# A change to a kernel

A Trainium2 kernel in Tile for eight cores. Each change is traced through the code before it is run; then its result is given, and at the end why.

## The inputs

From the reference program:

~~~python
D_MODEL = 1024
BATCH = 1
SEQ = 256
DEPTH = 1
CONV_DIM = 512
CONV_WIDTH = 31
CONV_GROUPS = 8
N_HEADS = 8
HEAD_DIM = 64
ATTN_DIM = N_HEADS * HEAD_DIM
Q_BLOCK = 128
N_EXPERTS = 64
TOP_K = 8
N_GROUPS = 8
TOPK_GROUPS = 4
EXPERT_DIM = 256
SHARED_DIM = 256
ROUTED_SCALE = 2.5
TOKEN_CHUNK_MAX = 1024
EPS = 1e-6
OFF_CONV = 0
OFF_Q = OFF_CONV + 2 * CONV_DIM
OFF_K = OFF_Q + ATTN_DIM
OFF_V = OFF_K + ATTN_DIM
OFF_F = OFF_V + ATTN_DIM
OFF_GC = OFF_F + N_HEADS
OFF_GA = OFF_GC + D_MODEL
IN_COLS = OFF_GA + D_MODEL
kernel_name = "hybrid_conformer_fox_moe_block"
_drawn_inputs = setup_float32
def setup_float32(seed: int = 0) -> dict:
    key = jax.random.key(0)
    ks = jax.random.split(key, 24)
    L, D = DEPTH, D_MODEL
    f32 = jnp.float32
    def nrm(k, shape, scale):
        return jax.random.normal(k, shape, f32) * scale
    return {
        "x": nrm(ks[0], (BATCH, SEQ, D), 1.0),
        "c": nrm(ks[1], (BATCH, D), 1.0),
        "w_ada": nrm(ks[2], (L, D, 6 * D), 0.1 * D ** -0.5),
        "b_ada": nrm(ks[3], (L, 6 * D), 0.02),
        "norm1_g": 1.0 + nrm(ks[4], (L, D), 0.02),
        "w_in": nrm(ks[5], (L, D, IN_COLS), D ** -0.5),
        "w_dw": nrm(ks[6], (L, CONV_WIDTH, CONV_DIM), CONV_WIDTH ** -0.5),
        "b_dw": nrm(ks[7], (L, CONV_DIM), 0.02),
        "conv_gn_g": 1.0 + nrm(ks[8], (L, CONV_DIM), 0.02),
        "conv_gn_b": nrm(ks[9], (L, CONV_DIM), 0.02),
        "w_conv_out": nrm(ks[10], (L, CONV_DIM, D), CONV_DIM ** -0.5),
        "q_norm_g": 1.0 + nrm(ks[11], (L, HEAD_DIM), 0.02),
        "k_norm_g": 1.0 + nrm(ks[12], (L, HEAD_DIM), 0.02),
        "b_forget": 2.0 + nrm(ks[13], (L, N_HEADS), 0.1),
        "w_attn_out": nrm(ks[14], (L, ATTN_DIM, D), ATTN_DIM ** -0.5),
        "w_out": nrm(ks[15], (L, D, D), D ** -0.5),
        "norm2_g": 1.0 + nrm(ks[16], (L, D), 0.02),
        "w_router": nrm(ks[17], (L, D, N_EXPERTS), D ** -0.5),
        "router_bias": nrm(ks[18], (L, N_EXPERTS), 0.01),
        "w_experts_gate_up": nrm(ks[19], (L, N_EXPERTS, D, 2 * EXPERT_DIM), D ** -0.5),
        "w_experts_down": nrm(ks[20], (L, N_EXPERTS, EXPERT_DIM, D), EXPERT_DIM ** -0.5),
        "w_shared_gate_up": nrm(ks[21], (L, D, 2 * SHARED_DIM), D ** -0.5),
        "w_shared_down": nrm(ks[22], (L, SHARED_DIM, D), SHARED_DIM ** -0.5),
    }
def setup_float32(seed=0):
    import zlib
    import numpy as np
    out = dict(_drawn_inputs(seed))
    spreads = {}
    factors = {'b_ada': 3.036,
     'norm1_g': 8.0,
     'w_dw': 2.863,
     'b_dw': 8.0,
     'conv_gn_g': 8.0,
     'conv_gn_b': 8.0,
     'q_norm_g': 8.0,
     'k_norm_g': 8.0,
     'b_forget': 8.0,
     'w_attn_out': 3.801,
     'norm2_g': 8.0,
     'router_bias': 6.606}
    for name, (base, spread) in spreads.items():
        noise = np.random.default_rng([zlib.crc32(name.encode()), seed]).standard_normal(out[name].shape)
        drawn = base * np.exp(spread * noise) if base else spread * noise
        out[name] = __import__('jax').numpy.asarray(drawn.astype(out[name].dtype))
    for name, factor in factors.items():
        out[name] = (out[name] * factor).astype(out[name].dtype)
    return out
def setup_inputs():
    return {k: jnp.asarray(v).astype(jnp.bfloat16) for k, v in setup_float32(0).items()}
~~~

## The kernel

This version passes the check below. Parts that the changes do not touch are left out, as marked.

~~~python
from concourse import bass, mybir
FP = mybir.dt.float32
BF = mybir.dt.bfloat16
AF = mybir.ActivationFunctionType
OP = mybir.AluOpType
AX = mybir.AxisListType
D = 1024
T = 256
KT = 8
OFF_Q, OFF_K, OFF_V, OFF_F, OFF_GC, OFF_GA = 1024, 1536, 2048, 2560, 2568, 3592
GROUPS = [list(range(8))]
EPS = 1e-6
def input_shard_spec():
    ax = ("core_a", "core_b", "hbm")
    return {
        "w_ada": (None, None, ax),
        "w_experts_gate_up": (None, ax, None, None),
        "w_experts_down": (None, ax, None, None),
    }
def kernel(tc, ins, outs):
    nc = tc.nc
    V, S, G, PE, SY = nc.vector, nc.scalar, nc.gpsimd, nc.tensor, nc.sync
# ... lines 23 to 25 left out
    with ExitStack() as st:
# ... lines 27 to 30 left out
        r3 = st.enter_context(tc.sbuf_pool(name="r3", bufs=1))
        xch = st.enter_context(tc.sbuf_pool(name="xch", bufs=1))
        S.preload_act_table_set("natural_log_exp_and_others")
        cvec = cst.tile([8, 128], BF, name="cvec")
        SY.dma_start(out=cvec[:], in_=ins["c"][0, :].rearrange("(r p) -> r p", p=128))
        xin = r1.tile([128, 2, D], BF, name="xin", offset=21536)
        vec = cst.tile([64, 128], BF, name="vec")
        for t in range(2):
            SY.dma_start(out=xin[:, t], in_=ins["x"][0, t * 128 : (t + 1) * 128, :])
        wada = r1.tile([128, KT, 768], BF, name="wada", offset=0)
# ... lines 41 to 46 left out
        dw = cst.tile([31, 2, 64], BF, name="dw")
        bdw = cst.tile([1, 64], BF, name="bdw")
        gnv = cst.tile([128, 2], BF, name="gnv")
        qkg = cst.tile([64, 2], BF, name="qkg")
        bfg = cst.tile([128, 1], BF, name="bfg")
        xown = cst.tile([32, D], BF, name="xown")
        win = r1.tile([128, KT, 193], BF, name="win", offset=12288)
        win2 = r1.tile([128, KT, 384], BF, name="win2", offset=15392)
# ... lines 55 to 60 left out
        def load_win(i):
            pos, off, n = sections[i]
            dst = win[:, :, pos : pos + n] if i < 4 else win2[:, :, pos - 193 : pos - 193 + n]
            SY.dma_start(out=dst, in_=winv[:, :, bass.ds(pid * n + off, n)])
        for i in range(4):
            load_win(i)
        modl = xch.tile([128, 6], FP, name="modl")
        moda = xch.tile([128, 8, 6], FP, name="moda")
        gc_s, ga_s = [xch.tile([128, 8, 32], FP, name=f"g{i}_s") for i in "ca"]
        gc_r, ga_r = [xch.tile([128, 8, 32], FP, name=f"g{i}_r") for i in "ca"]
        u_s = xch.tile([128, 8, 64], BF, name="u_s")
        u_r = xch.tile([128, 8, 64], BF, name="u_r")
        o_s = xch.tile([128, 8, 64], BF, name="o_s")
        o_r = xch.tile([128, 8, 64], BF, name="o_r")
        h_s = xch.tile([128, 256], BF, name="h_s")
        h_r = xch.tile([128, 8, 256], BF, name="h_r")
        cw_s = xch.tile([64, 32], BF, name="cw_s")
        cw_r = xch.tile([8, 8, 32], BF, name="cw_r")
        parts = ((0, 4), (4, 6), (6, 8))
        y_r = [xch.tile([128, 8, 32 * (b - a)], BF, name=f"y_r{i}") for i, (a, b) in enumerate(parts)]
        f_s = [xch.tile([32, 128 * (b - a)], BF, name=f"f_s{i}") for i, (a, b) in enumerate(parts)]
        f_all = xch.tile([128, 8, 256], BF, name="f_all")
# ... lines 83 to 89 left out
        )
        def send(i, dst, src, **kw):
            inc = cc.remote_dma_broadcast_einops(dst, src, remote_sem=cc.sems[i], **kw)
            cc.wait_inc(cc.sems[i], inc, acquire=[dst])
        def rsqrt(dst, src, scale, n, pool):
            p = src.shape[0]
            ln = pool.tile([p, n], FP, name="ln", bufs=2)
            S.activation(ln[:], src, AF.Ln, bias=eps[:p], scale=scale)
            S.activation(dst, ln[:], AF.Exp, scale=-0.5)
        w1 = st.enter_context(tc.sbuf_pool(name="w1", bufs=1))
        p1 = st.enter_context(tc.psum_pool(name="p1", bufs=1))
        def ps(shape, dt=FP):
            return p1.tile(shape, dt, name="ps", bufs=8)
        idf = cst.tile([128, 128], FP, name="idf")
        G.memset(idf[:], 0.0)
        G.affine_select(out=idf[:], in_=idf[:], compare_op=OP.not_equal, fill=1.0, base=0, pattern=[[-1, 128]], channel_multiplier=1)
        idb = cst.tile([128, 128], BF, name="idb")
        V.tensor_copy(idb[:], idf[:])
        onf = cst.tile([128, 128], FP, name="onf")
        G.memset(onf[:], 1.0)
        onb = cst.tile([2, 128], BF, name="onb")
        G.memset(onb[:], 1.0)
        eps = cst.tile([128, 1], FP, name="eps")
        G.memset(eps[:], EPS)
        ntri = cst.tile([128, 256], BF, name="ntri")
        G.memset(ntri[:], -1.0)
        G.affine_select(out=ntri[:], in_=ntri[:], compare_op=OP.is_ge, fill=0.0, base=0, pattern=[[1, 256]], channel_multiplier=-1)
        msk = cst.tile([128, 128], BF, name="msk")
        G.memset(msk[:], 0.0)
        G.affine_select(out=msk[:], in_=msk[:], compare_op=OP.is_ge, fill=-1e30, base=0, pattern=[[-1, 128]], channel_multiplier=1)
        us = cst.tile([128, 286], BF, name="us")
        G.memset(us[:, 0:30], 0.0)
        st.enter_context(tc.manual_schedule())
        zz = cst.tile([128, 512], BF, name="zz")
# ... lines 124 to 126 left out
        G.dma_start(out=xown[:], in_=ins["x"][0, bass.ds(pid * 32, 32), :])
        def warm(n):
            w_ = ps([128, 512])
            for _ in range(n):
                PE.matmul(w_[:], lhsT=zz[:, 0:128], rhs=zz[:], start=True, stop=True)
        def gate(ap):
            G.memset(ap, 0.0)
        cps = ps([128, 8], BF)
        PE.transpose(cps[:], cvec[:], idb[:8, :8])
        cT = w1.tile([128, 8], FP, name="cT")
        V.tensor_copy(cT[:], cps[:])
        ec = w1.tile([128, 8], FP, name="ec")
        S.activation(ec[:], cT[:], AF.Exp, scale=-1.0)
        V.tensor_scalar(out=ec[:], in0=ec[:], scalar1=1.0, scalar2=None, op0=OP.add)
        V.reciprocal(ec[:], ec[:])
        sc = w1.tile([128, 8], FP, name="sc")
        V.tensor_tensor(out=sc[:], in0=cT[:], in1=ec[:], op=OP.mult)
        schl = w1.tile([128, 8, 2], BF, name="schl")
        V.tensor_copy(schl[:, :, 0], sc[:])
        V.tensor_tensor(out=schl[:, :, 1], in0=sc[:], in1=schl[:, :, 0], op=OP.subtract)
        ssx = w1.tile([128, 2], FP, name="ssx")
        xnT = r2.tile([128, KT, T], FP, name="xnT", offset=0)
        sqx = r2.tile([128, 2, D], FP, name="sqx", offset=8192)
# ... lines 150 to 154 left out
        V.scalar_tensor_tensor(out=sqx[:, 1, :], in0=xin[:, 1, :], scalar=1.0, in1=xin[:, 1, :], op0=OP.mult, op1=OP.mult, accum_out=ssx[:, 1:2])
        rsx = w1.tile([128, 2], FP, name="rsx")
        rsqrt(rsx[:], ssx[:], 1.0 / D, 2, w1)
        rsxb = w1.tile([128, 2, 128], FP, name="eg")
        V.tensor_copy(rsxb[:], rsx[:].unsqueeze(2).to_broadcast([128, 2, 128]))
        mps = ps([128, 6, 2])
        def modulate(k0):
            for k in range(k0, k0 + 2):
                for i in range(6):
                    PE.matmul(mps[:, i, :], lhsT=wada[:, k, i * 128 : (i + 1) * 128], rhs=schl[:, k, :], start=(k == 0 and i == 0), stop=(k == KT - 1), skip_group_check=True)
# ... lines 165 to 172 left out
        rbs = w1.tile([128, T], FP, name="u32")
        S.copy(rbs[:], rbp[:])
        def normed(k2):
            V.tensor_tensor(out=xnT[:, 2 * k2 : 2 * k2 + 2, :], in0=xT[k2 // 2][:, 2 * (k2 % 2) : 2 * (k2 % 2) + 2, :], in1=rbs[:].unsqueeze(1).to_broadcast([128, 2, T]), op=OP.mult)
# ... lines 177 to 181 left out
        V.tensor_reduce(out=modl[:], in_=mps[:], axis=AX.X, op=OP.add)
# ... lines 183 to 193 left out
        wc = r3.tile([128, 4, D], BF, name="wc", offset=0)
# ... lines 195 to 198 left out
        wa = r3.tile([128, 4, D], BF, name="wa", offset=8192)
        SY.dma_start(out=wa[:], in_=ins["w_attn_out"][0].rearrange("(r p) n -> p r n", p=128))
        wo = r3.tile([128, KT, D], BF, name="wo", offset=16384)
        for i in range(2):
            SY.dma_start(out=wo[:, 4 * i : 4 * i + 4], in_=ins["w_out"][0].rearrange("(k p) n -> p k n", p=128)[:, 4 * i : 4 * i + 4])
        wr = cst.tile([128, KT, 64], BF, name="wr")
        SY.dma_start(out=wr[:], in_=ins["w_router"][0].rearrange("(k p) n -> p k n", p=128))
        rb = cst.tile([32, 64], BF, name="rb")
        SY.dma_start(out=rb[:], in_=ins["router_bias"][0:1, :].partition_broadcast(32))
        wsg = wts.tile([128, KT, 512], BF, name="wsg")
        wsgv = ins["w_shared_gate_up"][0].rearrange("(k p) n -> p k n", p=128)
        wsd = wts.tile([128, 2, D], BF, name="wsd")
        wg, wd = [None] * 8, [None] * 8
        late_g = {5: (r2, 0), 6: (r1, 0), 7: (r1, 8192)}
        late_d = {4: (r2, 12288), 5: (r2, 8192), 6: (r1, 16384), 7: (r1, 20480)}
        def load_half(e, i):
            SY.dma_start(out=wd[e][:, i], in_=ins["w_experts_down"][0, e, i * 128 : i * 128 + 128, :])
        def load_expert(e, which, gated=False, halves=False):
            late = (late_g, late_d)[which]
            shape = ([128, KT, 512], [128, 2, D])[which]
            nm = f"w{'gd'[which]}{e}"
            if e in late:
                a = late[e][0].tile(shape, BF, name=nm, offset=late[e][1])
            else:
                a = wts.tile(shape, BF, name=nm)
            if gated:
                gate(a[0:1, 0, 0:1])
            src = ins[("w_experts_gate_up", "w_experts_down")[which]][0, e]
            (wg, wd)[which][e] = a
            if not halves:
                SY.dma_start(out=a[:], in_=src.rearrange("(k p) n -> p k n", p=128))
# ... lines 230 to 232 left out
        vT = cst.tile([128, 64], FP, name="vT")
        V.tensor_copy(vT[:], vps[:])
        id2 = w1.tile([128, 64], FP, name="id2")
        V.tensor_tensor(out=id2[:], in0=idf[:, 0:64], in1=idf[:, 64:128], op=OP.add)
        dg = w1.tile([128, 32, 64], BF, name="dg")
        mod = cst.tile([128, 48], FP, name="mod")
        V.tensor_tensor(out=mod[:], in0=moda[:].rearrange("p r f -> p (r f)"), in1=vT[:, 0:48], op=OP.add)
        a1 = cst.tile([128, 8], FP, name="a1")
        V.scalar_tensor_tensor(out=a1[:], in0=mod[:, 8:16], scalar=1.0, in1=vT[:, 48:56], op0=OP.add, op1=OP.mult)
        shl = w1.tile([128, 8, 2], BF, name="shl")
        V.tensor_copy(shl[:, :, 0], mod[:, 0:8])
        V.tensor_tensor(out=shl[:, :, 1], in0=mod[:, 0:8], in1=shl[:, :, 0], op=OP.subtract)
        swp = ps([2, 193])
        hh = r2.tile([128, KT, T], BF, name="hh", offset=8192)
        hl = r2.tile([128, KT, T], BF, name="hl", offset=12288)
# ... lines 248 to 254 left out
        def projq(k):
            for t in range(2):
                for j, hx in enumerate((hh, hl)):
                    PE.matmul(q_[:, t, :], lhsT=hx[:, k, t * 128 : (t + 1) * 128], rhs=win[:, k, 0:193], start=(k == 0 and j == 0 and t == 0), stop=False, skip_group_check=True)
        def projT(p_, c0, ks):
            for k in ks:
                for j, hx in enumerate((hh, hl)):
                    PE.matmul(p_[:], lhsT=win2[:, k, c0 - 193 : c0 - 65], rhs=hx[:, k, :], start=(k == 0 and j == 0), stop=(k == KT - 1 and j == 1))
        ag, gc, ga = ps([128, T]), ps([128, T]), ps([128, T])
        bps0, bps = ps([128, 1, 2]), ps([128, 2, 2])
        def bias(i):
            for k in range(KT):
                PE.matmul(bps[:, i - 1, :] if i else bps0[:, 0, :], lhsT=win2[:, k, 128 * i : 128 * i + 128], rhs=shl[:, k, :], start=(k == 0), stop=(k == KT - 1))
# ... lines 268 to 277 left out
        wdw = w1.tile([128, 31], FP, name="wdw")
        V.tensor_copy(wdw[:], wtp[:])
        G.tensor_tensor(out=dg[:, 0:31], in0=id2[:].unsqueeze(1).to_broadcast([128, 31, 64]), in1=wdw[:].unsqueeze(2).to_broadcast([128, 31, 64]), op=OP.mult)
        sws = w1.tile([2, 2, 193], BF, name="sws")
        S.copy(sws[:, 0, :], swp[:])
        V.tensor_tensor(out=sws[:, 1, :], in0=swp[:], in1=sws[:, 0, :], op=OP.subtract)
# ... lines 284 to 287 left out
        xoT = cst.tile([128, KT, 32], FP, name="xoT")
        S.copy(xoT[:], xo_ps[:])
        projT(ag, 193, range(8))
        sqj = w1.tile([128, 2, 128], FP, name="sqj")
        S.activation(sqj[:], q_[:, :, 0:128], AF.Square)
        bia3 = w1.tile([128, 3], FP, name="bia3")
        V.tensor_reduce(out=bia3[:, 0:1], in_=bps0[:], axis=AX.X, op=OP.add)
        nbia = w1.tile([128, 1], FP, name="nbia")
        V.tensor_scalar(out=nbia[:], in0=bia3[:, 0:1], scalar1=-1.0, scalar2=None, op0=OP.mult)
        bf32 = w1.tile([128, 1], FP, name="bf32")
        V.tensor_copy(bf32[:], bfg[:])
        fl = w1.tile([128, 2], FP, name="fl")
        V.tensor_scalar(out=fl[:], in0=q_[:, :, 192], scalar1=bf32[:], scalar2=None, op0=OP.add)
        fa = w1.tile([128, 2], FP, name="fa")
        V.scalar_tensor_tensor(out=fa[:], in0=fl[:], scalar=-1.0, in1=fl[:], op0=OP.mult, op1=OP.min)
        ssq = w1.tile([128, 4], FP, name="ssq")
        V.tensor_reduce(out=ssq[:], in_=sqj[:].rearrange("p t (j d) -> p (t j) d", j=2), axis=AX.X, op=OP.add)
        fe = w1.tile([128, 2], FP, name="fe")
        S.activation(fe[:], fa[:], AF.Exp)
        S.activation(fe[:], fe[:], AF.Ln, bias=onf[:, 0:1])
        rsq = w1.tile([128, 4], FP, name="rsq")
        rsqrt(rsq[:], ssq[:], 1.0 / 64, 4, w1)
        lf = w1.tile([128, 2], FP, name="lf")
        V.scalar_tensor_tensor(out=lf[:], in0=fl[:], scalar=0.0, in1=fe[:], op0=OP.min, op1=OP.subtract)
        qkn = w1.tile([128, 2, 2, 64], FP, name="qkn")
        V.tensor_tensor(out=qkn[:], in0=q_[:, :, 0:128].rearrange("p t (j d) -> p t j d", j=2), in1=rsq[:].rearrange("p (t j) -> p t j", t=2).unsqueeze(3).to_broadcast([128, 2, 2, 64]), op=OP.mult)
        gqk = w1.tile([64, 2], FP, name="gqk")
        V.tensor_copy(gqk[:], qkg[:])
        gg = w1.tile([64, 1], FP, name="gg")
        V.scalar_tensor_tensor(out=gg[:], in0=gqk[:, 0:1], scalar=0.125, in1=gqk[:, 1:2], op0=OP.mult, op1=OP.mult)
        eg = w1.tile([64, T], FP, name="eg")
        S.activation(eg[:], ag[64:128, :], AF.Exp, bias=nbia[64:128, :], scale=-1.0)
        lfl = w1.tile([128, 2, 2], BF, name="lfl")
        V.tensor_copy(lfl[:, :, 0], lf[:])
        V.tensor_tensor(out=lfl[:, :, 1], in0=lf[:], in1=lfl[:, :, 0], op=OP.subtract)
        lfb = w1.tile([128, 2, 2, 128], BF, name="lfb")
# ... lines 324 to 330 left out
        qkh = w1.tile([64, 2, T], BF, name="qkh")
        qkl = w1.tile([64, 2, T], BF, name="qkl")
        V.tensor_scalar(out=eg[:], in0=eg[:], scalar1=1e18, scalar2=None, op0=OP.min)
# ... lines 334 to 337 left out
        V.scalar_tensor_tensor(out=qkl[:, 0, :], in0=qkT[:, 0, :], scalar=gg[:], in1=qkh[:, 0, :], op0=OP.mult, op1=OP.subtract)
        u32 = w1.tile([64, T], FP, name="u32")
        V.scalar_tensor_tensor(out=u32[:], in0=ag[0:64, :], scalar=bia3[0:64, 0:1], in1=eg[:], op0=OP.add, op1=OP.mult)
        V.tensor_tensor(out=qkl[:, 1, :], in0=qkT[:, 1, :], in1=qkh[:, 1, :], op=OP.subtract)
        S.copy(us[0:64, 30:], u32[:])
        V.tensor_tensor(out=us[64:128, 30:], in0=u32[:], in1=us[0:64, 30:], op=OP.subtract)
        vhl = w1.tile([128, 2, 2, 2, 64], BF, name="vhl")
        vb = q_[:, :, 128:192].unsqueeze(2).to_broadcast([128, 2, 2, 64])
        S.copy(vhl[:, :, 0], vb)
        prb = w1.tile([128, 2, T], FP, name="prb")
        mx = w1.tile([128, 2], FP, name="mx")
        sm = w1.tile([128, 2], FP, name="sm")
        ri = w1.tile([128, 2], FP, name="ri")
# ... lines 351 to 369 left out
        mv = w1.tile([128, 2, 2], FP, name="mv")
        rg = w1.tile([128, 2], FP, name="rg")
        cvs = [None, None]
        ey = w1.tile([128, 2, 128], FP, name="ey")
        y32 = w1.tile([128, 2, 128], FP, name="y32")
        def conv(t):
            cv = cvs[t] = ps([128, 64])
            PE.matmul(cv[:], lhsT=onb[0:1, :], rhs=bdw[:], start=True, stop=False)
            for k in range(31):
                PE.matmul(cv[:], lhsT=us[:, t * 128 + k : t * 128 + k + 128], rhs=dg[:, k, :], start=False, stop=(k == 30))
        def norm_stats(t):
            bs = w1.tile([128, 6], FP, name="bs", bufs=2)
            V.bn_stats(out=bs[:], in_=cvs[t][:])
            V.bn_aggr(out=mv[:, t, :], in_=bs[:])
            rsqrt(rg[:, t : t + 1], mv[:, t, 1:2], 1.0, 1, w1)
        def norm_apply(t):
            cn = w1.tile([128, 2, 64], FP, name="cn", bufs=2)
            V.tensor_scalar(out=cn[:], in0=cvs[t][:].unsqueeze(1).to_broadcast([128, 2, 64]), scalar1=mv[:, t, 0:1], scalar2=rg[:, t : t + 1], op0=OP.subtract, op1=OP.mult)
            return cn
        yT = ps([128, 2, 128])
        def turn(t, cn):
            PE.transpose(yT[:, t, :], cn[:].rearrange("p a b -> p (a b)"), idf[:])
        A2A = dict(rearrange="R p S f -> S p R f")
        conv(0)
        gnf = w1.tile([128, 4], FP, name="gnf")
        V.tensor_copy(gnf[:, 0:2], gnv[:])
        V.tensor_scalar(out=gnf[:, 2:4], in0=gnv[:], scalar1=-1.0, scalar2=None, op0=OP.mult)
        V.tensor_tensor(out=vhl[:, :, 1], in0=vb, in1=vhl[:, :, 0], op=OP.subtract)
        conv(1)
        norm_stats(0)
        def normalize(t):
            n = 128 * (t + 1)
            V.reciprocal(ri[:, t : t + 1], sm[:, t : t + 1])
            V.tensor_scalar(out=prb[:, t, :n], in0=prb[:, t, :n], scalar1=ri[:, t : t + 1], scalar2=None, op0=OP.mult)
        def silu_e(t):
            S.activation(ey[:, t], yT[:, t], AF.Exp, bias=gnf[:, 3:4], scale=gnf[:, 2:3])
        def silu_v(t):
            V.tensor_scalar(out=ey[:, t], in0=ey[:, t], scalar1=1e18, scalar2=None, op0=OP.min)
            V.tensor_scalar(out=y32[:, t], in0=yT[:, t], scalar1=gnf[:, 0:1], scalar2=gnf[:, 1:2], op0=OP.mult, op1=OP.add)
        def silu_s(t):
            S.activation(ey[:, t], ey[:, t], AF.Ln, bias=onf[:, 0:1])
            S.activation(ey[:, t], ey[:, t], AF.Exp, scale=-1.0)
        def u_hi(t):
            V.tensor_tensor(out=y32[:, t], in0=y32[:, t], in1=ey[:, t], op=OP.mult)
            S.copy(u_s[:, 4 * t : 4 * t + 4, 0:32], y32[:, t].rearrange("p (s f) -> p s f", s=4))
        def u_lo(t, eng):
            eng.tensor_tensor(out=u_s[:, 4 * t : 4 * t + 4, 32:64], in0=y32[:, t].rearrange("p (s f) -> p s f", s=4), in1=u_s[:, 4 * t : 4 * t + 4, 0:32], op=OP.subtract)
# ... lines 417 to 428 left out
        pth = w1.tile([128, 3, 128], BF, name="pth")
        ptl = w1.tile([128, 3, 128], BF, name="ptl")
        S.copy(pth[:], ptp[:])
        V.tensor_tensor(out=ptl[:], in0=ptp[:], in1=pth[:], op=OP.subtract)
        projT(gc, 321, range(5, 8))
        bias(2)
        V.tensor_reduce(out=bia3[:, 1:3], in_=bps[:], axis=AX.X, op=OP.add)
        V.tensor_scalar(out=gc_s[:], in0=gc[:].rearrange("p (s f) -> p s f", s=8), scalar1=bia3[:, 1:2], scalar2=-40.0, op0=OP.add, op1=OP.max)
# ... lines 437 to 440 left out
        V.tensor_scalar(out=ey[:, 1], in0=ey[:, 1], scalar1=1e18, scalar2=None, op0=OP.min)
# ... lines 442 to 451 left out
        V.tensor_scalar(out=y32[:, 1], in0=yT[:, 1], scalar1=gnf[:, 0:1], scalar2=gnf[:, 1:2], op0=OP.mult, op1=OP.add)
        V.tensor_tensor(out=o_s[:, :, 32:64], in0=ov, in1=o_s[:, :, 0:32], op=OP.subtract)
# ... lines 454 to 466 left out
        def pairs(src, nm):
            c_ = w1.tile([128, 4, 64], BF, name=nm)
            v_ = src[:].rearrange("p (i j) f -> p i j f", j=2)
            V.tensor_copy(c_[0:64], v_[0:64, :, 0, :])
            V.tensor_copy(c_[64:128], v_[64:128, :, 1, :])
            return c_
        def sigm(src, nm):
            s_ = w1.tile([128, 8, 32], FP, name=nm)
            S.activation(s_[:], src[:], AF.Exp, scale=-1.0)
            S.activation(s_[:], s_[:], AF.Ln, bias=onf[:, 0:1])
            S.activation(s_[:], s_[:], AF.Exp, scale=-1.0)
            return s_
        def yproj(w_, src):
            p_ = [ps([128, 4, 64]) for _ in range(2)]
            for nt in range(8):
                for r in range(4):
                    PE.matmul(p_[nt // 4][:, nt % 4, :], lhsT=w_[:, r, nt * 128 : (nt + 1) * 128], rhs=src[:, r, :], start=(r == 0), stop=(r == 3))
            return p_
        def half(t, h):
            return t[:, 4 * h : 4 * h + 4]
        def fold(dst, p_, h):
            V.tensor_reduce(out=half(dst, h), in_=p_[h][:].rearrange("p k (j t) -> p k t j", j=2), axis=AX.X, op=OP.add)
        def tt(dst, x_, y_, op, h, eng=None):
            (eng or V).tensor_tensor(out=half(dst, h), in0=half(x_, h), in1=half(y_, h), op=op)
        def bk(ap):
            return ap.unsqueeze(2).to_broadcast([128, KT, 32])
        warm(3)
        oc = pairs(o_r, "oc_")
        V.tensor_scalar(out=ga_s[:], in0=ga[:].rearrange("p (s f) -> p s f", s=8), scalar1=bia3[:, 2:3], scalar2=-40.0, op0=OP.add, op1=OP.max)
# ... lines 496 to 498 left out
        uc = pairs(u_r, "uc_")
        pc = yproj(wc, uc)
        sga = sigm(ga_r, "u32")
        ya = w1.tile([128, KT, 32], FP, name="sqj")
        yc = w1.tile([128, KT, 32], FP, name="qkn")
        mg = w1.tile([128, KT, 64], BF, name="qkh")
# ... lines 505 to 510 left out
        def mg_hi(h):
            S.copy(half(mg, h)[:, :, 0:32], half(yc, h))
        def mg_lo(h):
            V.tensor_tensor(out=half(mg, h)[:, :, 32:64], in0=half(yc, h), in1=half(mg, h)[:, :, 0:32], op=OP.subtract)
# ... lines 515 to 522 left out
        a2 = cst.tile([128, 8], FP, name="a2")
        V.scalar_tensor_tensor(out=a2[:], in0=mod[:, 32:40], scalar=1.0, in1=vT[:, 56:64], op0=OP.add, op1=OP.mult)
# ... lines 525 to 530 left out
        x1 = w1.tile([128, KT, 32], FP, name="qkl")
        x1k = cst.tile([128, KT, 32], FP, name="x1k")
        sq = w1.tile([128, KT, 32], FP, name="lfb")
        h2 = w1.tile([128, KT, 32], FP, name="vhl")
# ... lines 535 to 537 left out
        sqr = w1.tile([128, 2, 32], FP, name="sqr")
# ... lines 539 to 548 left out
        rs2 = w1.tile([128, 32], FP, name="rs2")
        rsqrt(rs2[:], rp[:], 1.0 / D, 32, w1)
        h2h = h_s[:].rearrange("p (k t) -> p k t", k=KT)
        h2l = w1.tile([128, KT, 32], BF, name="h2l")
        rs2b, sh2b = rs2[:].unsqueeze(1).to_broadcast([128, KT, 32]), bk(mod[:, 24:32])
        def split(dst, x_, y_, op):
            for eng, ks in ((V, slice(0, 5)), (G, slice(5, KT))):
                eng.tensor_tensor(out=dst[:, ks], in0=x_[:, ks], in1=y_[:, ks], op=op)
# ... lines 557 to 566 left out
        for i, x_ in enumerate((h2h, h2l)):
            for k in range(KT):
                PE.matmul(lp[:], lhsT=x_[:, k, :], rhs=wr[:, k, :], start=(i == 0 and k == 0), stop=(i == 1 and k == KT - 1))
        sp = ps([128, 4, 32])
        for f in range(4):
            for k in range(KT):
                PE.matmul(sp[:, f, :], lhsT=wsg[:, k, f * 128 : (f + 1) * 128], rhs=h2h[:, k, :], start=(k == 0), stop=(k == KT - 1))
        y_s = [r3.tile([128, 8, 32 * (b - a)], BF, name=f"y_s{i}", offset=512 * a) for i, (a, b) in enumerate(parts)]
        cwb = r3.tile([128, 8, T], BF, name="cwb", offset=12288)
        acts = [r3.tile([128, 2, T], BF, name=f"ac{e}", offset=4096 + 1024 * e) for e in range(8)]
        sgs = [r3.tile([128, 2, T], BF, name=f"sg{e}", offset=16384 + 1024 * e) for e in range(2)]
        ucs = [r3.tile([128, 2, T], BF, name=f"uc{e}", offset=18432 + 1024 * e) for e in range(2)]
        acc = [None] * 8
        hsel = [r3.tile([128, KT, T], BF, name=f"hs{i}", offset=20480 + 4096 * i) for i in range(2)]
        rkb = r3.tile([128, 6, T], BF, name="rkb", offset=28672)
        iot = r3.tile([128, T], BF, name="iot", offset=31744)
        G.iota(iot[:], [[1, T]], base=1, channel_multiplier=0, allow_small_or_imprecise_dtypes=True)
        pcol = w1.tile([128, 2], FP, name="pcol")
        G.iota(pcol[:], [[128, 2]], base=1, channel_multiplier=1, allow_small_or_imprecise_dtypes=True)
        def gate_up_half(e, p_, j):
            for f in range(2):
                dst = p_[:, f, :].rearrange("p (r t) -> p r t", r=8)
                for k in range(KT):
                    PE.matmul(dst, lhsT=wg[e][:, k, j * 256 + f * 128 : j * 256 + f * 128 + 128], rhs=h_r[:, :, k * 32 : (k + 1) * 32], start=(k == 0), stop=(k == KT - 1))
        def act(e, up):
            uc = ucs[e % 2]
            V.tensor_tensor(out=uc[:], in0=up[:], in1=cwb[:, e, :].unsqueeze(1).to_broadcast([128, 2, T]), op=OP.mult)
            V.tensor_tensor(out=acts[e][:], in0=uc[:], in1=sgs[e % 2][:], op=OP.mult)
        def down(e, part):
            for nt in range(*parts[part]):
                if acc[nt] is None:
                    if nt < 6:
                        b_ = ps([128, 2, T])
                        acc[nt], acc[nt + 1] = b_[:, 0, :], b_[:, 1, :]
                    else:
                        b_ = ps([128, T])
                        acc[nt] = b_[:]
                for k in range(2):
                    PE.matmul(acc[nt], lhsT=wd[e][:, k, nt * 128 : (nt + 1) * 128], rhs=acts[e][:, k, :], start=(e == 0 and k == 0 and (nt >= 6 or nt % 2 == 0)), stop=(e == 7 and k == 1), skip_group_check=True)
        def evac(part):
            a, b = parts[part]
            yv = y_s[part][:].rearrange("p s (n t) -> p s n t", n=b - a)
            for nt in range(a, b):
                src, g2 = acc[nt].rearrange("p (s t) -> p s t", s=8), mod[:, 40 + nt : 41 + nt]
                if nt in (0, 1, 6):
                    V.tensor_scalar(out=yv[:, :, nt - a, :], in0=src, scalar1=g2, scalar2=None, op0=OP.mult)
                else:
                    S.mul(yv[:, :, nt - a, :], src, g2)
            send(6 + part, y_r[part][:], y_s[part][:], rearrange="R p S f -> S p R f")
        def finish1(part):
            a, b = parts[part]
            fp = ps([128, 32 * (b - a)])
            PE.matmul(fp[:], lhsT=idf[:], rhs=xs[:, a:b, :].rearrange("p k t -> p (k t)"), start=True, stop=False)
            if part == 2:
                warm(2)
            for r in range(8):
                PE.matmul(fp[:], lhsT=idb[:], rhs=y_r[part][:, r, :], start=False, stop=(r == 7))
            return fp
        def finish2(part, fp):
            a, b = parts[part]
            n = b - a
            fb = w1.tile([128, 4, 32], BF, name="fb", bufs=2)
            V.tensor_copy(fb[:, :n], fp[:].rearrange("p (k t) -> p k t", k=n))
            ft = ps([32, 512], BF)
            for k in range(n):
                PE.transpose(ft[:, k * 128 : (k + 1) * 128], fb[:, k, :], idb[:])
            V.tensor_copy(f_s[part][:], ft[:, : n * 128])
            send(9 + part, f_r[part], f_s[part][:], repeat="R p (q f) -> S (q p) R f", sizes={"q": n // 2})
            for q in range(n // 2):
                c0 = a * 128 + q * 256
                SY.dma_start(out=out[0][:, c0 : c0 + 256].rearrange("(r p) f -> p r f", r=8), in_=f_r[part][q * 32 : (q + 1) * 32])
        gp0, up0 = ps([128, 2, T]), ps([128, 2, T])
        gate_up_half(0, gp0, 0)
        gate_up_half(0, up0, 1)
        scr = w1.tile([32, 64], FP, name="scr")
        S.activation(scr[:], lp[:], AF.Exp, scale=-1.0)
        S.copy(hsel[0][:].rearrange("p k (r t) -> p k r t", r=8), h_r[:].rearrange("p r (k t) -> p k r t", k=KT))
        V.tensor_scalar(out=scr[:], in0=scr[:], scalar1=1.0, scalar2=None, op0=OP.add)
        V.reciprocal(scr[:], scr[:])
        bia = w1.tile([32, 64], FP, name="bia")
        V.tensor_tensor(out=bia[:], in0=scr[:], in1=rb[:], op=OP.add)
        g8 = w1.tile([32, 8, 8], FP, name="g8")
        for g in range(8):
            V.max(out=g8[:, g, :], in_=bia[:, g * 8 : (g + 1) * 8])
        gs = w1.tile([32, 8], FP, name="gs")
        V.tensor_tensor(out=gs[:], in0=g8[:, :, 0], in1=g8[:, :, 1], op=OP.add)
        gt8 = w1.tile([32, 8], FP, name="gt8")
        V.max(out=gt8[:], in_=gs[:])
        V.memset(gt8[:, 4:8], 3e38)
        gr = w1.tile([32, 8], FP, name="gr")
        V.match_replace(out=gr[:], in_to_replace=gt8[:], in_values=gs[:], imm_value=-3e30)
        pen = w1.tile([32, 8], FP, name="pen")
        V.tensor_tensor(out=pen[:], in0=gr[:], in1=gs[:], op=OP.is_equal)
        b3 = bia[:].rearrange("p (g e) -> p g e", g=8)
        V.scalar_tensor_tensor(out=b3, in0=pen[:].unsqueeze(2).to_broadcast([32, 8, 8]), scalar=-1e30, in1=b3, op0=OP.mult, op1=OP.add)
        t8 = w1.tile([32, 8], FP, name="t8")
        V.max(out=t8[:], in_=bia[:])
        rep = w1.tile([32, 64], FP, name="rep")
        V.match_replace(out=rep[:], in_to_replace=t8[:], in_values=bia[:], imm_value=-3e30)
        sel = w1.tile([32, 64], FP, name="sel")
        V.tensor_tensor(out=sel[:], in0=rep[:], in1=bia[:], op=OP.not_equal)
        wsum = w1.tile([32, 1], FP, name="wsum")
        cw = w1.tile([32, 64], FP, name="cw")
        V.scalar_tensor_tensor(out=cw[:], in0=sel[:], scalar=1.0, in1=scr[:], op0=OP.mult, op1=OP.mult, accum_out=wsum[:])
        V.reciprocal(wsum[:], wsum[:])
        V.tensor_scalar(out=cw[:], in0=cw[:], scalar1=wsum[:], scalar2=2.5, op0=OP.mult, op1=OP.mult)
        sa = w1.tile([128, 2, 32], FP, name="sa")
        S.activation(sa[:], sp[:, 0:2, :], AF.Silu)
        sb = w1.tile([128, 2, 32], BF, name="sb")
        V.tensor_tensor(out=sb[:], in0=sa[:], in1=sp[:, 2:4, :], op=OP.mult)
        S.activation(sgs[0][:], gp0[:], AF.Silu)
        cwp = ps([64, 32])
        PE.transpose(cwp[:], cw[:], idf[:32, :32])
        w1_hn = w1.tile([128, 2, D], BF, name="dg")
        hn_ps = [ps([128, KT, 128], BF) for _ in range(2)]
        for t in range(2):
            for k in range(KT):
                PE.transpose(hn_ps[t][:, k, :], hsel[0][:, k, t * 128 : (t + 1) * 128], idb[:])
        V.tensor_copy(cw_s[:], cwp[:])
        for t in range(2):
            S.copy(w1_hn[:, t, :], hn_ps[t][:].rearrange("p k n -> p (k n)"))
        inc5 = cc.remote_dma_broadcast_einops(cw_r[:], cw_s[:], remote_sem=cc.sems[5], rearrange="R (S e) t -> S e R t")
        load_expert(2, 0, gated=True)
        for e, which in ((3, 0), (4, 0), (5, 0), (6, 0), (4, 1), (5, 1), (7, 0), (6, 1), (7, 1)):
            load_expert(e, which)
        cc.wait_inc(cc.sems[5], inc5, acquire=[cw_r[:]])
        sdp = ps([128, KT, 32])
        for nt in range(8):
            for k in range(2):
                PE.matmul(sdp[:, nt, :], lhsT=wsd[:, k, nt * 128 : (nt + 1) * 128], rhs=sb[:, k, :], start=(k == 0), stop=(k == 1))
        cwr = cw_r[:].rearrange("p r t -> p (r t)")
        mk = w1.tile([8, T], BF, name="sqj")
        V.tensor_scalar(out=mk[:], in0=cwr, scalar1=0.0, scalar2=None, op0=OP.is_gt)
        rk = w1.tile([8, T], FP, name="lfb")
        V.tensor_tensor_scan(out=rk[:], data0=onf[0:8, 0:1].to_broadcast([8, T]), data1=mk[:], initial=0.0, op0=OP.mult, op1=OP.add)
        rkm = w1.tile([8, T], BF, name="qkn")
        V.tensor_tensor(out=rkm[:], in0=rk[:], in1=mk[:], op=OP.mult)
        sels = [w1.tile([128, 2, T], BF, name=nm) for nm in ("eg", "u32")]
        selTs = [w1.tile([128, 2, T], BF, name=nm) for nm in ("ey", "y32")]
        ans = [w1.tile([128, 2, T], BF, name=nm) for nm in ("qkh", "qkl")]
        for an in ans:
            G.memset(an[:, 1, :], 0.0)
        def make_sel(e):
            for t in range(2):
                V.tensor_scalar(out=sels[e % 2][:, t, :], in0=iot[:], scalar1=rm[:, t, e : e + 1], scalar2=None, op0=OP.is_equal)
        def make_selT(e):
            for c in range(2):
                V.tensor_scalar(out=selTs[e % 2][:, c, :], in0=rkb[:, e - 2, :], scalar1=pcol[:, c : c + 1], scalar2=None, op0=OP.is_equal)
        def bcast(dst, src, e):
            cp = ps([128, 2, T])
            for j in range(2):
                PE.matmul(cp[:, j, :], lhsT=idb[0:8, e + j : e + j + 1].to_broadcast([8, 128]), rhs=src, start=True, stop=True)
            S.copy(dst, cp[:])
        gp1, up1 = ps([128, 2, T]), ps([128, 2, T])
        gate_up_half(1, gp1, 0)
        bcast(cwb[:, 0:2, :], cwr, 0)
        npz = ps([1, 8])
        PE.matmul(npz[:], lhsT=rk[:, T - 1 : T], rhs=idf[0:8, 0:8], start=True, stop=True)
        rmp = ps([128, 2, 8], BF)
        for t in range(2):
            PE.transpose(rmp[:, t, :], rkm[:, t * 128 : (t + 1) * 128], idb[0:8, 0:8])
        ni = w1.tile([1, 2, 8], mybir.dt.int32, name="ni")
        V.tensor_scalar(out=ni[:, 0, :], in0=npz[:], scalar1=1.0, scalar2=None, op0=OP.max)
        nx = w1.tile([1, 8], FP, name="nx")
        V.tensor_scalar(out=nx[:], in0=npz[:], scalar1=128.0, scalar2=127.0, op0=OP.is_gt, op1=OP.mult)
        V.tensor_scalar(out=ni[:, 1, :], in0=nx[:], scalar1=1.0, scalar2=None, op0=OP.add)
        rm = w1.tile([128, 2, 8], FP, name="rm")
        V.tensor_copy(rm[:], rmp[:])
        make_sel(2)
        why = "clamped to 1 from below, and no expert has more than all 256 tokens"
        shp, shm = {}, {}
        def lengths(engs, pat):
            kinds = {PE: mybir.EngineType.PE, S: mybir.EngineType.Activation, V: mybir.EngineType.DVE}
            for row, regs, p in ((0, shp, pat), (1, shm, lambda m: pat(m, 128))):
                if row and V in engs:
                    engs = [g for g in engs if g is not V]
                if not engs:
                    continue
                _, vals = nc.values_load_multi_w_load_instructions(
                    ni[0:1, row, 2:8], engines={kinds[g] for g in engs}, min_val=1, max_val=256, skip_runtime_bounds_check_because=why
                )
                for g in engs:
                    regs[g] = [g.shape_register(6 * row + i) for i in range(6)]
                    for i in range(0, 6, 3):
                        g.move_shape(regs[g][i : i + 3], [p(v) for v in vals[i : i + 3]])
        def dyn(g, ap, e, regs=None):
            return ap.shape_from_register((regs or shp)[g][e - 2])
        bcast(rkb[:, 0:2, :], rkm[:], 2)
        bcast(cwb[:, 2:4, :], cwr, 2)
        for e in (4, 6):
            bcast(rkb[:, e - 2 : e, :], rkm[:], e)
            bcast(cwb[:, e : e + 2, :], cwr, e)
        gate_up_half(1, up1, 1)
        S.activation(sgs[1][:], gp1[:], AF.Silu)
        act(0, up0)
        xs = cst.tile([128, KT, 32], FP, name="xs")
        V.tensor_tensor(out=xs[:], in0=sdp[:], in1=bk(mod[:, 40:48]), op=OP.mult)
        V.tensor_tensor(out=xs[:], in0=xs[:], in1=x1k[:], op=OP.add)
        lengths([PE], lambda n, w=256: [(1, n)])
        lengths([S, V], lambda n, w=256: [(1, n), (w if w == 256 else 128, 2)])
        hnat = w1_hn
        def gather(e, engs=(S, V)):
            for b in range(4):
                g_ = ps([128, 2, T])
                for kk in range(2):
                    k = 2 * b + kk
                    for t in range(2):
                        PE.matmul(dyn(PE, g_[:, kk, :], e), lhsT=hnat[:, t, k * 128 : (k + 1) * 128], rhs=dyn(PE, sels[e % 2][:, t, :], e), start=(t == 0), stop=(t == 1))
                g = engs[b % 2]
                hv, gv = dyn(g, hsel[e % 2][:, 2 * b : 2 * b + 2, :], e), dyn(g, g_[:], e)
                if g is S:
                    S.activation(hv, gv, AF.Copy)
                else:
                    V.tensor_copy(hv, gv)
        def gate_up_s(e):
            gp, up = ps([128, 2, T]), ps([128, 2, T])
            for f in range(4):
                for k in range(KT):
                    PE.matmul(dyn(PE, (gp, up)[f // 2][:, f % 2, :], e), lhsT=wg[e][:, k, f * 128 : (f + 1) * 128], rhs=dyn(PE, hsel[e % 2][:, k, :], e), start=(k == 0), stop=(k == KT - 1))
            S.activation(dyn(S, sgs[e % 2][:], e), dyn(S, gp[:], e), AF.Silu)
            V.tensor_copy(dyn(V, ucs[e % 2][:], e), dyn(V, up[:], e))
            V.tensor_tensor(out=ucs[e % 2][:], in0=ucs[e % 2][:], in1=sgs[e % 2][:], op=OP.mult)
        def turn_s(e):
            tp = ps([128, 2, T], BF)
            an = ans[e % 2]
            for f in range(2):
                PE.transpose(tp[:, 0, f * 128 : (f + 1) * 128], ucs[e % 2][:, f, 0:128], idb[:])
            for f in range(2):
                PE.matmul(dyn(PE, tp[:, 1, f * 128 : (f + 1) * 128], e, shm), lhsT=ucs[e % 2][:, f, 128:256], rhs=dyn(PE, idb[:], e, shm), is_transpose=True, start=True, stop=True)
            S.copy(an[:, 0, :], tp[:, 0, :])
            S.activation(dyn(S, an[:, 1, :].rearrange("p (f n) -> p f n", f=2), e, shm), dyn(S, tp[:, 1, :].rearrange("p (f n) -> p f n", f=2), e, shm), AF.Copy)
        def expand(e):
            xp_ = ps([128, 2, T])
            an, sT = ans[e % 2], selTs[e % 2]
            for f in range(2):
                PE.matmul(xp_[:, f, :], lhsT=an[:, 0, f * 128 : (f + 1) * 128], rhs=sT[:, 0, :], start=True, stop=False, skip_group_check=True)
                for h in range(2):
                    hs_ = slice(h * 128, h * 128 + 128)
                    PE.matmul(dyn(PE, xp_[:, f, hs_], e, shm), lhsT=an[:, 1, f * 128 : (f + 1) * 128], rhs=dyn(PE, sT[:, 1, hs_], e, shm), start=False, stop=True, skip_group_check=True)
            V.tensor_tensor(out=acts[e][:], in0=xp_[:], in1=cwb[:, e, :].unsqueeze(1).to_broadcast([128, 2, T]), op=OP.mult)
        make_sel(3)
        gather(2, (S, S))
        act(1, up1)
        down(0, 0)
        gate_up_s(2)
        gather(3)
        make_selT(2)
        down(1, 0)
        turn_s(2)
        make_selT(3)
        make_sel(4)
        for e in range(3, 7):
            gate_up_s(e)
            expand(e - 1)
            gather(e + 1)
            make_selT(e + 1)
            if e < 6:
                make_sel(e + 2)
            if e > 3:
                down(e - 2, 0)
            else:
                down(0, 1)
                down(1, 1)
                warm(1)
            turn_s(e)
        down(5, 0)
        expand(6)
        gate_up_s(7)
        down(6, 0)
        turn_s(7)
        down(2, 1)
        down(3, 1)
        expand(7)
        down(4, 1)
        down(5, 1)
        down(7, 0)
        evac(0)
        down(6, 1)
        down(7, 1)
        evac(1)
        for e in range(8):
            down(e, 2)
        evac(2)
        finish2(0, finish1(0))
# ... lines 851 to 853 left out
~~~

## The check

Each version is built for the chip and then run in the instruction-level simulator with its race detector on. The run must end, and the outputs must be finite and agree with the reference within bounds. A version can fail by a data race, a semaphore race, a deadlock, NaN or inf, wrong values, a read of memory that it has not written, or a refusal by the build. The simulator fills memory that was never written with NaN and refuses most reads of bytes that still belong to an earlier tile. Tile gives a tile its slot at its first write; tiles of one tag take their slots in the order in which the code first writes them, while other ready work may be reordered; a deadlock over slots is found when the kernel is built.

## Change 1, to the kernel above

~~~diff
--- before.py
+++ after.py
@@ -578,8 +578,8 @@
         ucs = [r3.tile([128, 2, T], BF, name=f"uc{e}", offset=18432 + 1024 * e) for e in range(2)]
         acc = [None] * 8
         hsel = [r3.tile([128, KT, T], BF, name=f"hs{i}", offset=20480 + 4096 * i) for i in range(2)]
-        rkb = r3.tile([128, 6, T], BF, name="rkb", offset=28672)
-        iot = r3.tile([128, T], BF, name="iot", offset=31744)
+        rkb = r3.tile([128, 7, T], BF, name="rkb", offset=28672)
+        iot = r3.tile([128, T], BF, name="iot", offset=32256)
         G.iota(iot[:], [[1, T]], base=1, channel_multiplier=0, allow_small_or_imprecise_dtypes=True)
         pcol = w1.tile([128, 2], FP, name="pcol")
         G.iota(pcol[:], [[128, 2]], base=1, channel_multiplier=1, allow_small_or_imprecise_dtypes=True)
@@ -588,11 +588,8 @@
                 dst = p_[:, f, :].rearrange("p (r t) -> p r t", r=8)
                 for k in range(KT):
                     PE.matmul(dst, lhsT=wg[e][:, k, j * 256 + f * 128 : j * 256 + f * 128 + 128], rhs=h_r[:, :, k * 32 : (k + 1) * 32], start=(k == 0), stop=(k == KT - 1))
-        def act(e, up):
-            uc = ucs[e % 2]
-            V.tensor_tensor(out=uc[:], in0=up[:], in1=cwb[:, e, :].unsqueeze(1).to_broadcast([128, 2, T]), op=OP.mult)
-            V.tensor_tensor(out=acts[e][:], in0=uc[:], in1=sgs[e % 2][:], op=OP.mult)
         def down(e, part):
+            first = acc[parts[part][0]] is None
             for nt in range(*parts[part]):
                 if acc[nt] is None:
                     if nt < 6:
@@ -602,7 +599,7 @@
                         b_ = ps([128, T])
                         acc[nt] = b_[:]
                 for k in range(2):
-                    PE.matmul(acc[nt], lhsT=wd[e][:, k, nt * 128 : (nt + 1) * 128], rhs=acts[e][:, k, :], start=(e == 0 and k == 0 and (nt >= 6 or nt % 2 == 0)), stop=(e == 7 and k == 1), skip_group_check=True)
+                    PE.matmul(acc[nt], lhsT=wd[e][:, k, nt * 128 : (nt + 1) * 128], rhs=acts[e][:, k, :], start=(first and k == 0 and (nt >= 6 or nt % 2 == 0)), stop=(e == 7 and k == 1), skip_group_check=True)
         def evac(part):
             a, b = parts[part]
             yv = y_s[part][:].rearrange("p s (n t) -> p s n t", n=b - a)
@@ -683,17 +680,12 @@
             for k in range(KT):
                 PE.transpose(hn_ps[t][:, k, :], hsel[0][:, k, t * 128 : (t + 1) * 128], idb[:])
         V.tensor_copy(cw_s[:], cwp[:])
-        for t in range(2):
-            S.copy(w1_hn[:, t, :], hn_ps[t][:].rearrange("p k n -> p (k n)"))
+        V.tensor_tensor(out=ucs[0][:], in0=up0[:], in1=sgs[0][:], op=OP.mult)
         inc5 = cc.remote_dma_broadcast_einops(cw_r[:], cw_s[:], remote_sem=cc.sems[5], rearrange="R (S e) t -> S e R t")
         load_expert(2, 0, gated=True)
-        for e, which in ((3, 0), (4, 0), (5, 0), (6, 0), (4, 1), (5, 1), (7, 0), (6, 1), (7, 1)):
+        for e, which in ((3, 0), (4, 0), (5, 0), (6, 0), (4, 1), (7, 0), (5, 1), (6, 1), (7, 1)):
             load_expert(e, which)
         cc.wait_inc(cc.sems[5], inc5, acquire=[cw_r[:]])
-        sdp = ps([128, KT, 32])
-        for nt in range(8):
-            for k in range(2):
-                PE.matmul(sdp[:, nt, :], lhsT=wsd[:, k, nt * 128 : (nt + 1) * 128], rhs=sb[:, k, :], start=(k == 0), stop=(k == 1))
         cwr = cw_r[:].rearrange("p r t -> p (r t)")
         mk = w1.tile([8, T], BF, name="sqj")
         V.tensor_scalar(out=mk[:], in0=cwr, scalar1=0.0, scalar2=None, op0=OP.is_gt)
@@ -711,28 +703,37 @@
                 V.tensor_scalar(out=sels[e % 2][:, t, :], in0=iot[:], scalar1=rm[:, t, e : e + 1], scalar2=None, op0=OP.is_equal)
         def make_selT(e):
             for c in range(2):
-                V.tensor_scalar(out=selTs[e % 2][:, c, :], in0=rkb[:, e - 2, :], scalar1=pcol[:, c : c + 1], scalar2=None, op0=OP.is_equal)
+                V.tensor_scalar(out=selTs[e % 2][:, c, :], in0=rkb[:, e - 1, :], scalar1=pcol[:, c : c + 1], scalar2=None, op0=OP.is_equal)
         def bcast(dst, src, e):
-            cp = ps([128, 2, T])
-            for j in range(2):
+            n = dst.shape[1]
+            cp = ps([128, n, T])
+            for j in range(n):
                 PE.matmul(cp[:, j, :], lhsT=idb[0:8, e + j : e + j + 1].to_broadcast([8, 128]), rhs=src, start=True, stop=True)
             S.copy(dst, cp[:])
-        gp1, up1 = ps([128, 2, T]), ps([128, 2, T])
-        gate_up_half(1, gp1, 0)
+        def hn_copy(t):
+            S.copy(w1_hn[:, t, :], hn_ps[t][:].rearrange("p k n -> p (k n)"))
+        sdp = ps([128, KT, 32])
+        for nt in range(8):
+            for k in range(2):
+                PE.matmul(sdp[:, nt, :], lhsT=wsd[:, k, nt * 128 : (nt + 1) * 128], rhs=sb[:, k, :], start=(k == 0), stop=(k == 1))
+        hn_copy(0)
         bcast(cwb[:, 0:2, :], cwr, 0)
+        hn_copy(1)
+        bcast(cwb[:, 2:4, :], cwr, 2)
         npz = ps([1, 8])
         PE.matmul(npz[:], lhsT=rk[:, T - 1 : T], rhs=idf[0:8, 0:8], start=True, stop=True)
         rmp = ps([128, 2, 8], BF)
         for t in range(2):
             PE.transpose(rmp[:, t, :], rkm[:, t * 128 : (t + 1) * 128], idb[0:8, 0:8])
+        V.tensor_tensor(out=acts[0][:], in0=ucs[0][:], in1=cwb[:, 0, :].unsqueeze(1).to_broadcast([128, 2, T]), op=OP.mult)
+        rm = w1.tile([128, 2, 8], FP, name="rm")
         ni = w1.tile([1, 2, 8], mybir.dt.int32, name="ni")
         V.tensor_scalar(out=ni[:, 0, :], in0=npz[:], scalar1=1.0, scalar2=None, op0=OP.max)
         nx = w1.tile([1, 8], FP, name="nx")
         V.tensor_scalar(out=nx[:], in0=npz[:], scalar1=128.0, scalar2=127.0, op0=OP.is_gt, op1=OP.mult)
         V.tensor_scalar(out=ni[:, 1, :], in0=nx[:], scalar1=1.0, scalar2=None, op0=OP.add)
-        rm = w1.tile([128, 2, 8], FP, name="rm")
         V.tensor_copy(rm[:], rmp[:])
-        make_sel(2)
+        make_sel(1)
         why = "clamped to 1 from below, and no expert has more than all 256 tokens"
         shp, shm = {}, {}
         def lengths(engs, pat):
@@ -743,22 +744,17 @@
                 if not engs:
                     continue
                 _, vals = nc.values_load_multi_w_load_instructions(
-                    ni[0:1, row, 2:8], engines={kinds[g] for g in engs}, min_val=1, max_val=256, skip_runtime_bounds_check_because=why
+                    ni[0:1, row, 1:8], engines={kinds[g] for g in engs}, min_val=1, max_val=256, skip_runtime_bounds_check_because=why
                 )
                 for g in engs:
-                    regs[g] = [g.shape_register(6 * row + i) for i in range(6)]
-                    for i in range(0, 6, 3):
+                    regs[g] = [g.shape_register(7 * row + i) for i in range(7)]
+                    for i in range(0, 7, 3):
                         g.move_shape(regs[g][i : i + 3], [p(v) for v in vals[i : i + 3]])
         def dyn(g, ap, e, regs=None):
-            return ap.shape_from_register((regs or shp)[g][e - 2])
-        bcast(rkb[:, 0:2, :], rkm[:], 2)
-        bcast(cwb[:, 2:4, :], cwr, 2)
-        for e in (4, 6):
-            bcast(rkb[:, e - 2 : e, :], rkm[:], e)
-            bcast(cwb[:, e : e + 2, :], cwr, e)
-        gate_up_half(1, up1, 1)
-        S.activation(sgs[1][:], gp1[:], AF.Silu)
-        act(0, up0)
+            return ap.shape_from_register((regs or shp)[g][e - 1])
+        bcast(rkb[:, 0:2, :], rkm[:], 1)
+        bcast(rkb[:, 2:4, :], rkm[:], 3)
+        down(0, 0)
         xs = cst.tile([128, KT, 32], FP, name="xs")
         V.tensor_tensor(out=xs[:], in0=sdp[:], in1=bk(mod[:, 40:48]), op=OP.mult)
         V.tensor_tensor(out=xs[:], in0=xs[:], in1=x1k[:], op=OP.add)
@@ -804,39 +800,40 @@
                     hs_ = slice(h * 128, h * 128 + 128)
                     PE.matmul(dyn(PE, xp_[:, f, hs_], e, shm), lhsT=an[:, 1, f * 128 : (f + 1) * 128], rhs=dyn(PE, sT[:, 1, hs_], e, shm), start=False, stop=True, skip_group_check=True)
             V.tensor_tensor(out=acts[e][:], in0=xp_[:], in1=cwb[:, e, :].unsqueeze(1).to_broadcast([128, 2, T]), op=OP.mult)
+        make_sel(2)
+        gather(1, (S, S))
+        bcast(cwb[:, 4:6, :], cwr, 4)
+        bcast(rkb[:, 4:6, :], rkm[:], 5)
+        gate_up_s(1)
+        gather(2)
+        make_selT(1)
+        bcast(cwb[:, 6:8, :], cwr, 6)
+        turn_s(1)
+        make_selT(2)
         make_sel(3)
-        gather(2, (S, S))
-        act(1, up1)
-        down(0, 0)
-        gate_up_s(2)
-        gather(3)
-        make_selT(2)
-        down(1, 0)
-        turn_s(2)
-        make_selT(3)
-        make_sel(4)
-        for e in range(3, 7):
+        bcast(rkb[:, 6:7, :], rkm[:], 7)
+        for e in range(2, 7):
             gate_up_s(e)
             expand(e - 1)
             gather(e + 1)
             make_selT(e + 1)
             if e < 6:
                 make_sel(e + 2)
-            if e > 3:
+            if e > 2:
                 down(e - 2, 0)
             else:
                 down(0, 1)
-                down(1, 1)
-                warm(1)
             turn_s(e)
+        expand(6)
+        for e in range(1, 4):
+            down(e, 1)
+        gate_up_s(7)
+        for e in range(1, 4):
+            down(e, 2)
+        turn_s(7)
         down(5, 0)
-        expand(6)
-        gate_up_s(7)
+        expand(7)
         down(6, 0)
-        turn_s(7)
-        down(2, 1)
-        down(3, 1)
-        expand(7)
         down(4, 1)
         down(5, 1)
         down(7, 0)
@@ -844,7 +841,7 @@
         down(6, 1)
         down(7, 1)
         evac(1)
-        for e in range(8):
+        for e in (0, 4, 5, 6, 7):
             down(e, 2)
         evac(2)
         finish2(0, finish1(0))
~~~

### Trace

1. The diff in order.
 - `rkb` grows from 6 to 7 planes of T; `iot` moves to offset 32256.
 - `act` is removed, and with it the products that wrote `ucs` and `acts` for experts 0 and 1.
 - `down` computes `first` and uses it for `start`.
 - The two `w1_hn` copies move into `hn_copy`; `ucs[0]=up0*sgs[0]` is added; the load of (7,0) goes ahead of (5,1); `sdp` moves later.
 - `make_selT` indexes `e - 1`; `bcast` takes n from its destination.
 - `gp1`, `up1`, both `gate_up_half(1, ...)` calls and the Silu into `sgs[1]` go; `acts[0]` is written directly; `make_sel(1)` replaces `make_sel(2)`.
 - The length load covers 1:8, with registers `7 * row + i`.
 - The main sequence now gathers expert 1 too, runs its loop over e=2..6, and opens part 2 of `acc` early.

2. Space in r3. `rkb` is 7*256*2 = 3584 bytes, from 28672 to 32256. `iot` is 512 bytes, to 32768. `wo` already ends at 16384+16384 = 32768, so the pool's extent does not grow, and `rkb` and `iot` do not overlap each other.

3. Indices of `rkb`. `bcast(rkb[:, 0:2, :], rkm[:], 1)` selects identity columns 1 and 2, hence experts 1 and 2 in planes 0 and 1. The calls with 3 and 5 fill planes 2..5 with experts 3..6. The call with 7 has n=1 and fills plane 6. `make_selT(e)` reads plane e-1: plane 0 at e=1, 3 at e=4, 6 at e=7. Each plane is written earlier in the code; the last comes before the loop, whose e=6 trip reads it. `cwb` planes 4..7 are filled before the loop, while `expand(4)` first runs at e=5. Consistent.

4. Does each accumulator receive eight experts and one start? Part 0: `down(0, 0)` sees `acc[0]` None and starts nt 0 and 2; e=3..6 adds experts 1..4; then 5, 6, 7. Part 1: 0 at e=2, then 1..3, 4, 5, 6, 7. Part 2: `down(1, 2)` finds None and starts nt 6 and 7 in separate banks; 2, 3, then 0, 4..7 follow. nt 1, 3 and 5 share a bank with the preceding tile and rely on its start clearing that bank's bits; the Trainium skill (PSUM page) says a first matmul clears the whole 2 KiB bank, and nt-1 is issued first. The sums are complete.

5. Can the eight `ps` slots deadlock? After `hn_ps`, seven tiles exist: gp0, up0, lp, sp, cwp and two hn. `sdp` is the eighth. The next tile needs one released: lp, gp0 and up0 have consumers already issued, including the new `ucs[0]` product. At the tail the accumulators hold 2+1+2 = 5 banks. gp and up of expert 7 make 7, `tp` makes 8, and `xp_` can take a slot of gp or up, whose S and V readers precede it. In the loop three accumulators leave five slots, and each gather tile is evacuated right after its matmuls. No cycle shows.

6. Length registers. `ni[0:1, row, 1:8]` has 7 values; register numbers run 0..6 and 7..13, and `range(0, 7, 3)` gives slices of 3, 3 and 1. `dyn` subtracts 1, so e=1 uses the first. The count of available registers is not printed and the Trainium skill does not say; nothing here rests on it.

7. Moved copies and loads. `hn_copy(0)` and `hn_copy(1)` come before `gather(1)` reads `hnat`. `ucs[0]` reads `up0` from PSUM and `sgs[0]` from SBUF, one PSUM input, legal on VectorE. `acts[0]` reads `ucs[0]` and `cwb` plane 0, both written earlier. The moved load (7,0) touches r1 8192..16384 and the load (5,1) that it passes touches r2 8192..12288, disjoint ranges. All close.

8. The removed writes: who fills all of `sgs[1]` and `ucs[1]` now? Before, `S.activation(sgs[1][:], gp1[:], AF.Silu)` wrote all 512 columns of `sgs[1]`, and `act(1, up1)` wrote all of `ucs[1]`. Both are gone. The remaining writers ahead of the product are in `gate_up_s`: `S.activation(dyn(S, sgs[e % 2][:], e), ...)` and `V.tensor_copy(dyn(V, ucs[e % 2][:], e), ...)`, whose shape is `[(1, n), (256, 2)]`, so only n of each 256 columns.

9. Trip e=1. `gate_up_s(1)` is the first user of index 1. n is the token count of expert 1: 256 tokens times 8 choices over 64 experts averages 32, so n well below 256 is expected. With n=32, columns 32..255 of both halves stay unwritten. The next line is `V.tensor_tensor(out=ucs[e % 2][:], in0=ucs[e % 2][:], in1=sgs[e % 2][:], op=OP.mult)`, with full static operands: it reads all 512 columns of each.

10. What do those bytes hold? `sgs[1]` lies at 17408..18432 and `ucs[1]` at 19456..20480, inside `wo` at 16384..32768. They belong to the earlier tile `wo`, as no write under the new names reached them. Could an omitted line fill them? The lists are created after the last omission in this stretch, and the code from there to `gate_up_s(1)` is printed with no memset on either. `ans` gets its `G.memset`; these two do not.

11. Comparison with index 0. `sgs[0]` is fully written by the Silu of `gp0`, `ucs[0]` by the new product, so `gate_up_s(2)` meets initialised tails there. `hsel[1]` is first written through `dyn` in `gather(1)`, but is read only through `dyn` with the same n, so its tail is never read. The fault is confined to `sgs[1]` and `ucs[1]`.

12. Would values expose it otherwise? Stale `wo` numbers are finite and the tail meets zeros in `selTs`, so the final sums could survive; the refusal concerns the read itself. It occurs on every schedule with n below 256. No earlier build fault or race was found, so the forecast is a refused read of another tile's bytes in the product of `gate_up_s(1)`.

Verdict before the run: it reads memory that it has not written, or goes out of bounds (chance of passing: 6 in 100).

### Result

The version read memory that it had not written, or went out of bounds.

~~~text
concourse.bass_interp.WorkerFailure: Worker process crashed during simulation: 1 (exit code 1), 2 (exit code 1), 3 (exit code 1), 4 (exit code 1), 5 (exit code 1), 6 (exit code 1), 7 (exit code 1), 8 (exit code 1)
Worker 1 raised RuntimeError: Attempt to read data for sbuf tensor uc1_1052 (id: 152) accessed memory that's potentially conflicting with
- wo_339 (line 201, id: 61)
(The other workers' errors are in this exception's `raised`, and on stderr.)
~~~

## Trying a fix

Steps 8 to 10 found this. `uc1_1052` is `ucs[1]`, bytes 19456 to 20480 inside `wo_339` from `line 201`; worker 1 reports the read. A repair can initialise both `ucs[1]` and `sgs[1]` in full before `gate_up_s(1)`; two fills beside the `ans` fill do so.

~~~diff
--- before.py
+++ after.py
@@ -699,4 +699,6 @@
         for an in ans:
             G.memset(an[:, 1, :], 0.0)
+        for buf in (sgs[1], ucs[1]):
+            G.memset(buf[:], 0.0)
         def make_sel(e):
             for t in range(2):
~~~

Both fills cover 512 columns before the short writes, so the static product reads initialised bytes and zero tails stay finite. No bytes or PSUM slots are added. The fills wait for the last matmul on `wo`, which precedes them in code. The remaining risk is a fault that the first refusal hid, in the length registers, slot order or sums; the traced counts of experts and starts look complete. Chance of passing: 87 in 100.

The patched version passed the check.

The patched version passes, which confirms that the two full fills close the refused read; it was not run on a chip. The patch cures the fault: the tails now hold defined zeros. It keeps all of the change and adds only two Pool fills. The product in `gate_up_s` could instead be cut to n columns, with the tails read by `turn_s` then filled too. No run tested either fill alone. The forecast places the last matmul on `wo`; that rests on left-out lines.

## Why change 1 failed

The deciding rule is the check's: most reads of bytes that still belong to an earlier tile are refused, this product's among them, and a write of n columns takes over only those columns. Before the change, the Silu of `gp1` into all of `sgs[1]` and the first product of `act(1, up1)` into all of `ucs[1]` protected the full-width product.

On a chip the tails would hold leftover `wo` data or products of it; the code multiplies those rows by zeros of `selTs`, since no rank exceeds the count. Finite leftovers therefore likely change nothing; not run.

The trace in hindsight. Steps 8 to 10 decided it, and the message confirms tile and owner. Step 4 holds: `if e > 2: down(e - 2, 0)` gives experts 1 to 4, and the even nt of each shared bank is issued first. Step 5 rightly counts no accumulator after `hn_ps`, as the first opens only at `down(0, 0)`; the patched version shows that no slot deadlock arises. Step 9's mean of 32 over the 64 experts is exact; the count of expert 1 itself is not printed. The patched version also bears out step 3 on `rkb` and the register numbering of step 6. Step 6 goes too far in saying that nothing rests on the count of registers: the old numbers ended at 11, the new ones reach 13, and the patched version shows that the build and the simulator take them.

To carry over. When a change removes a full-width write of a buffer that later gets only register-length writes, check whether any later read still covers the full width, and whose bytes lie in the tail.
